# A change to a kernel

A Trainium2 kernel in Tile. Each change is traced through the code before it is run; then its result is given, and at the end why.

## The inputs

From the reference program:

~~~python
D_MODEL = 1024
BATCH = 1
SEQ = 512
DEPTH = 2
GRID_W = 64
CTX_LEN = 256
N_HEADS = 8
QK_NOPE = 64
QK_ROPE = 32
V_DIM = 64
Q_LORA = 256
KV_LORA = 128
ROPE_BASE = 10000.0
Q_BLOCK = 128
SGU_DIM = 256
SGU_HEADS = 4
CHUNK = 128
POOL_DIM = 256
POOL_WINDOWS = (2, 4, 8, 16)
N_POOL = len(POOL_WINDOWS)
POOL_GDIM = POOL_DIM // N_POOL
FOURIER_DIM = 256
FOURIER_HEADS = 4
ATTN_DIM = N_HEADS * V_DIM
MIX_DIM = ATTN_DIM + SGU_DIM + POOL_DIM + FOURIER_DIM
OFF_Q = 0
OFF_KV = OFF_Q + Q_LORA
OFF_KR = OFF_KV + KV_LORA
OFF_SGU = OFF_KR + QK_ROPE
OFF_POOL = OFF_SGU + 2 * SGU_DIM
OFF_FOURIER = OFF_POOL + POOL_DIM
IN_DIM = OFF_FOURIER + FOURIER_DIM
D_FF = ((8 * D_MODEL + 3 * 256 - 1) // (3 * 256)) * 256
LN_EPS = 1e-6
DEEPNORM_ALPHA = (2.0 * DEPTH) ** 0.25
DEEPNORM_BETA = (8.0 * DEPTH) ** -0.25
kernel_name = 'hybrid_parallel_mixer_dit'
~~~

The reference program's inputs, by name, type and shape:

~~~text
x: float32 [1, 512, 1024]
c: float32 [1, 1024]
ctx: float32 [1, 256, 1024]
c_ctx: float32 [1024]
w_mod: float32 [2, 1024, 6144]
b_mod: float32 [2, 6144]
w_in: float32 [2, 1024, 1440]
q_norm: float32 [2, 256]
w_uq: float32 [2, 256, 768]
kv_norm: float32 [2, 128]
w_uk: float32 [2, 128, 512]
w_uv: float32 [2, 128, 512]
sgu_ln_g: float32 [2, 256]
sgu_ln_b: float32 [2, 256]
w_spatial: float32 [2, 4, 128, 128]
b_spatial: float32 [2, 4, 128]
w_pool: float32 [2, 4, 64, 64]
pool_scale: float32 [2, 256]
w_fourier: float32 [2, 256, 256]
w_out: float32 [2, 1280, 1024]
ln1_g: float32 [2, 1024]
ln1_b: float32 [2, 1024]
w_ffn1: float32 [2, 1024, 2816]
w_ffn3: float32 [2, 1024, 2816]
w_ffn2: float32 [2, 2816, 1024]
ln2_g: float32 [2, 1024]
ln2_b: float32 [2, 1024]
~~~

## The kernel

This version passes the check below. Parts that the changes do not touch are left out, as marked.

~~~python
import math
from contextlib import ExitStack
import numpy as np
import concourse.bass as bass
import concourse.tile as tile
from concourse import mybir
from concourse.masks import make_identity
from concourse._compat import with_exitstack
F32 = mybir.dt.float32
F32R = mybir.dt.float32r
AF = mybir.ActivationFunctionType
ALU = mybir.AluOpType
AX = mybir.AxisListType.X
P = 128
D = 1024
KD = D // P
LX, LC = 512, 256
NTX, NTC = LX // P, LC // P
NT = NTX + NTC
LJ = LX + LC
NH = 8
DFF = 2816
NF = DFF // P
ALPHA = 4.0 ** 0.25
EPS = 1e-6
QSCALE = 96.0 ** -0.5
POOLW = (2, 4, 8, 16)
OA, OB, OD, OC = 0, 416, 928, 1184
NA, NB_, ND, NC_ = 416, 512, 256, 256
NAT = 448
UW = 1032
KO = (4, 5, 6, 7, 8, 9, 0, 1, 2, 3)
WW = 1032
PC, PX, PL = 8, 280, 800
FX, FC = LX // 2 + 2, LC // 2 + 2
def host_tables():
# ... lines 37 to 42 left out
    sgn = np.tile(np.repeat([-1.0, 1.0], 8), 2)
# ... lines 44 to 54 left out
    def dft(L):
        n = L // 2 + 2
        tt = np.arange(L)[:, None]
        k = np.arange(n)[None]
        a = 2 * np.pi * ((tt * k) % L) / L
        c, s = np.cos(a), np.sin(a)
        s[(2 * tt * k) % L == 0] = 0.0
        c[:, L // 2 + 1:] = 0.0
        s[:, L // 2:] = 0.0
        return np.stack([c, s], 1) / math.sqrt(L * 64.0)
    cnt = np.zeros((P, 2, 5, 8))
    e = np.arange(8)
    for gi, w in enumerate(POOLW):
# ... lines 68 to 80 left out
def hybrid_kernel(ctx: ExitStack, tc: tile.TileContext, out: bass.AP, g: dict):
    nc = tc.nc
    cp = ctx.enter_context(tc.tile_pool(name="cp", bufs=1))
    stp = ctx.enter_context(tc.tile_pool(name="stp", bufs=8))
    yp = ctx.enter_context(tc.tile_pool(name="yp", bufs=5))
    sp = ctx.enter_context(tc.tile_pool(name="sp", bufs=4))
    wp = ctx.enter_context(tc.tile_pool(name="wp", bufs=5))
    up = ctx.enter_context(tc.tile_pool(name="up", bufs=22))
    rvp = ctx.enter_context(tc.tile_pool(name="rvp", bufs=3))
    ps2 = ctx.enter_context(tc.tile_pool(name="ps2", bufs=2, space=bass.MemoryType.PSUM))
    ps1 = ctx.enter_context(tc.tile_pool(name="ps1", bufs=4, space=bass.MemoryType.PSUM))
    drp = ctx.enter_context(tc.tile_pool(name="drp", bufs=1, space=bass.MemoryType.DRAM))
    cnt = [0]
    def nm(s):
        cnt[0] += 1
        return f"{s}_{cnt[0]}"
    def U(dt=F32, n=UW):
        return up.tile([P, UW], dt, tag="U", name=nm("u"))[:, :n]
    def Y(n=512):
        return yp.tile([P, 512], F32, tag="Y", name=nm("y"))[:, :n]
    def ST(n):
        return stp.tile([P, 16], F32, tag="st", name=nm("st"))[:, :n]
    def BC():
        return U(n=D)
    def S4(n=UW):
        return sp.tile([P, UW], F32, tag="S4", name=nm("s4"))[:, :n]
    def W8():
        return wp.tile([P, 2, WW], F32R, tag="W8", name=nm("w8"))
    def PS():
        return ps1.tile([P, 512], F32, tag="S", name=nm("ps"))
    def PD():
        return ps2.tile([P, 2, 512], F32, tag="D", name=nm("pd"))
    scoped = [None]
    kT, ckvT = [], []
    def phase(kind):
        if scoped[0] is not None:
            scoped[0].__exit__(None, None, None)
            scoped[0] = None
        if kind is None:
            return
        scoped[0] = tc.tile_pool(name=nm(kind), bufs={"inp": 10, "att": 1, "ffn": 14}[kind], reuse_waits="tile")
        sc[0] = scoped[0].__enter__()
        if kind == "att":
            kT[:] = [sc[0].tile([P, 2, LJ], F32R, name=nm("kT")) for _ in range(3)]
            ckvT[:] = [sc[0].tile([P, 2, LJ], F32R, name=nm("ckvT"))]
    sc = [None]
    def I(dt=F32, n=UW):
        return sc[0].tile([P, UW], dt, tag="I", name=nm("i"))[:, :n]
    def FT(dt=F32, n=D):
        return sc[0].tile([P, UW], dt, tag="F", name=nm("f"))[:, :n]
    def E(dt=F32):
        return sc[0].tile([P, LJ], dt, tag="E", name=nm("e"), bufs=6)
    f = lambda ap: ap.bitcast(F32)
    A_ = nc.scalar
    V_ = nc.vector
    G_ = nc.gpsimd
    T_ = nc.tensor
    def split(hi, lo, src, eng=None):
        A_.copy(out=hi, in_=src)
        (eng or V_).tensor_tensor(out=lo, in0=src, in1=f(hi), op=ALU.subtract)
    def mm3(ps, lh, ll, rh, rl, start, stop):
        T_.matmul(ps, lhsT=ll, rhs=rh, start=start, stop=False)
        T_.matmul(ps, lhsT=lh, rhs=rl, start=False, stop=False)
        T_.matmul(ps, lhsT=lh, rhs=rh, start=False, stop=stop)
    WOFF = 100
    def wload(src, shape, gate=None):
        n = int(np.prod(shape))
        st = S4(n)
# ... lines 149 to 158 left out
    ident = cp.tile([P, P], F32, name="ident")
    make_identity(nc, ident)
    mhalf = cp.tile([P, 8], F32, name="mhalf")
    V_.memset(mhalf, -0.5)
    rq = cp.tile([P, LX], F32, name="rq")
    rk = cp.tile([P, 2, NTX, 32], F32, name="rk")
    cb = cp.tile([P, 2, P], F32, name="cb")
    ic = cp.tile([P, 2, 5, 8], F32, name="ic")
    modT = cp.tile([P, 2, 4, 2, KD], F32, name="modT")
    PV = cp.tile([P, 2, 41], F32, name="PV")
    sst = cp.tile([P, KD, 32], F32, name="sst")
    gd = drp.tile([2, 2, 2, D], F32, name="gd")
    xn = drp.tile([LX, D], F32, name="xn")
    xc = drp.tile([LC, D], F32, name="xc")
    rd = [[drp.tile([P, D], F32, name=f"rd{l}_{i}") for i in range(NT)] for l in range(2)]
    yd = [[drp.tile([P, LJ], F32, name=f"yd{l}_{i}") for i in range(NF)] for l in range(2)]
    bte = [cp.tile([P, 256], F32, name=f"bte{i}") for i in range(2)]
# ... lines 176 to 182 left out
    def params(l):
        pr = Y(P)
        r = 0
        for n, k in (("q_norm", 2), ("kv_norm", 1), ("ln1_g", 8), ("ln1_b", 8), ("ln2_g", 8), ("ln2_b", 8),
                     ("pool_scale", 2)):
            nc.sync.dma_start(out=pr[r:r + k], in_=g[n][l:l + 1, :].rearrange("o (k p) -> (o k) p", p=P))
            r += k
        nc.sync.dma_start(out=pr[r:r + 4], in_=g["b_spatial"][l])
        yield
        p = PS()
        T_.transpose(p[:, :41], pr[:41], ident[:41, :41])
        V_.tensor_copy(PV[:, l], p[:, :41])
    pv = lambda l, o, k: PV[:, l, o + k:o + k + 1]
    PQ, PKV, PG1, PB1, PG2, PB2, PPS, PBS = 0, 2, 3, 11, 19, 27, 35, 37
    def mods(l, types, c0, n, early=False, run_ahead=False, src_=None):
# ... lines 198 to 205 left out
        if early:
            for k in range(KD):
                w = U(n=4 * n)
                nc.sync.dma_start(out=w.rearrange("p (t c) -> p t c", t=2),
                                  in_=src[k, :, types[0]:types[0] + 2, c0:c0 + 2 * n])
                we.append([w[:, :2 * n], w[:, 2 * n:]])
            yield
        def wk(k):
            if early:
                return we[k]
            ws = []
            for ty in types:
                w = (src_ or S4)(n=2 * n)
                nc.sync.dma_start(out=w, in_=src[k, :, ty, c0:c0 + 2 * n])
                ws.append(w)
            return ws
        ps = None
# ... lines 223 to 225 left out
        ps = PS()
        for k in range(KD):
            ws = nx
            if not run_ahead:
                ws = wk(k) if k else nx
            for j in range(4):
                T_.matmul(ps[32 * j:32 * j + 32, :n], lhsT=sst[:, k, :], rhs=ws[j // 2][:, (j % 2) * n:(j % 2 + 1) * n],
                          start=(k == 0), stop=(k == KD - 1), tile_position=(0, 32 * j))
            if run_ahead and k < KD - 1:
                nx = wk(k + 1)
            yield
        m = Y(n)
        V_.tensor_tensor(out=m, in0=ps[:, :n], in1=bt, op=ALU.add)
        pt = None
        ni = n // P
        for i, ty in enumerate(types):
# ... lines 242 to 246 left out
            slot = {0: 0, 1: 1, 3: 2, 4: 3}[ty]
            if pt is None:
                pt = PS()
                for q in range(ni):
# ... lines 251 to 258 left out
    def run(gen):
        for _ in gen:
            pass
    filler = []
    def fill(n=1):
        while n and filler:
            try:
                next(filler[0])
                n -= 1
            except StopIteration:
                filler.pop(0)
    plan, ready, pos = [], {}, [0]
    def ahead(n):
        while pos[0] < min(n, len(plan)):
            key, thunk = plan[pos[0]]
            ready[key] = thunk()
            pos[0] += 1
    def getw(key, la=2):
        i = index[key]
        ahead(i + 1 + la)
        return ready.pop(key)
    index = {}
    def add(key, src, shape, gate=None):
        index[key] = len(plan)
        plan.append((key, lambda: wload(src, shape, gate)))
    def addraw(key, src, shape):
        def thunk():
            n = int(np.prod(shape))
            st = S4(n)
            nc.sync.dma_start(out=st.rearrange("p (a b) -> p a b", a=shape[0]), in_=src)
            return st
        index[key] = len(plan)
        plan.append((key, thunk))
    def fold(l, slot, s, pg, pb):
        ab = cp.tile([P, 2, KD], F32, name=nm("ab"))
        V_.tensor_tensor(out=ab[:, 0], in0=pg, in1=modT[:, l, slot + 1, s], op=ALU.mult)
        V_.tensor_tensor(out=ab[:, 1], in0=pb, in1=modT[:, l, slot + 1, s], op=ALU.mult)
        V_.tensor_tensor(out=ab[:, 1], in0=ab[:, 1], in1=modT[:, l, slot, s], op=ALU.add)
        return ab[:, 0], ab[:, 1]
    def to_hT(tiles, dst, Acol, Bcol, ks=range(KD)):
        n = len(tiles) * P
        for k in ks:
            ps = PS()
            for i, t in enumerate(tiles):
                T_.transpose(ps[:, i * P:(i + 1) * P], t[:, k * P:(k + 1) * P], ident)
            y = Y(n)
            A_.activation(out=y, in_=ps[:, :n], func=AF.Identity, scale=Acol[:, k:k + 1], bias=Bcol[:, k:k + 1])
            d = dst(k)
            split(d[:, 0], d[:, 1], y)
    def rstd(var, n, scale, out_):
        G_.tensor_scalar(out=out_, in0=var, scalar1=scale, scalar2=EPS, op0=ALU.mult, op1=ALU.add)
        G_.tensor_tensor(out=out_, in0=out_, in1=mhalf[:, :n], op=ALU.pow)
    def ln_stats(src, w):
        st = stp.tile([P, 4, 6], F32, tag="bn", name=nm("bn"))
        nch = (w + 511) // 512
        for i in range(nch):
            V_.bn_stats(out=st[:, i], in_=src[:, i * 512:min(w, (i + 1) * 512)])
        mv = ST(3)
        V_.bn_aggr(out=mv[:, 0:2], in_=st[:, :nch].rearrange("p a b -> p (a b)"))
        rstd(mv[:, 1:2], 1, 1.0, mv[:, 2:3])
        return mv
    def gates(l, which, s, src=None):
        t = (src or BC)()
        nc.sync.dma_start(out=t, in_=gd[l, which, s:s + 1, :].to_broadcast([P, D]))
        return t
    def lnbc(name, l, scale=None, src=None):
        t = (src or BC)()
        nc.sync.dma_start(out=t, in_=g[name][l:l + 1, :].to_broadcast([P, D]))
        if scale is not None:
            A_.mul(t, t, scale)
        return t
    class Stream:
        def __init__(self, s, l):
            self.s = s
            self.nt = NTX if s == 0 else NTC
            self.L = self.nt * P
            self.jt = NTC if s == 0 else 0
            self.off = self.jt * P
        def alloc(self, n, src=None):
            r = []
            if self.s == 0:
                for _ in range(n):
                    r.append((src or U)(F32R, 1024).rearrange("p (a b) -> p a b", a=2))
            else:
                for i in range(0, n, 2):
                    t = (src or U)(F32R, 1024).rearrange("p (k a b) -> p k a b", k=2, a=2)
                    r += [t[:, j] for j in range(min(2, n - i))]
            return r
    def inproj(l, groups, make_h):
        at = {}
# ... lines 349 to 352 left out
        for gi, grp in enumerate(groups):
            c0 = 0 if (l == 0 or grp[0][0].s == 0) else 256
            acc = []
            for i in range(0, len(grp), 2):
                if l == 1 or i < 4:
                    d = PD()
                    acc += [d[:, 0], d[:, 1]]
                else:
                    acc += [PS(), PS()]
            for k in range(KD):
                if k % 2 == 0:
                    w = getw(("A", l, gi, k), 1)
                if l == 0:
                    extras(k)
                make_h(k, grp)
                if l == 0 and k < 4:
                    fill(2)
                for (st, t), a in zip(grp, acc):
                    h = st.hT[k]
                    ts_ = slice(t * P, (t + 1) * P)
                    mm3(a[:, c0:NA], h[:, 0, ts_], h[:, 1, ts_], w[0][:, k % 2], w[1][:, k % 2], k == 0, k == KD - 1)
            if gi + 1 < len(groups):
                for k in range(NPRE):
                    make_h(k, groups[gi + 1])
            for i, ((st, t), ac) in enumerate(zip(grp, acc)):
                if i % 2 == 0:
                    u2 = U(n=2 * NAT).rearrange("p (a n) -> p a n", a=2)
                a = u2[:, i % 2]
                at[(st.s, t)] = a
                if i % 2:
                    A_.copy(out=a[:, c0:NA], in_=ac[:, c0:NA])
                else:
                    V_.tensor_copy(a[:, c0:NA], ac[:, c0:NA])
            ahead(index[("A", l, gi, 6)] + 3)
            if l == 0 and gi == 0:
                filler[:0] = later
            for st, t in grp:
                a = at[(st.s, t)]
                j = st.jt + t
                junk = Y(256)
                if c0 == 0:
                    A_.activation(out=junk, in_=a[:, 0:256], func=AF.Square, accum_out=ssq[:, j:j + 1])
                A_.activation(out=junk[:, :P], in_=a[:, 256:384], func=AF.Square, accum_out=ssq[:, 6 + j:7 + j])
            j0 = grp[0][0].jt + grp[0][1]
            j1 = j0 + len(grp)
            if len(grp) == NT:
                j0, j1 = 0, NT
            for i, n in ((0, 256), (6, 128)):
                G_.tensor_scalar(out=rs[:, i + j0:i + j1], in0=ssq[:, i + j0:i + j1], scalar1=1.0 / n, scalar2=EPS,
                                 op0=ALU.mult, op1=ALU.add)
                G_.tensor_tensor(out=rs[:, i + j0:i + j1], in0=rs[:, i + j0:i + j1], in1=mhalf[:, :j1 - j0], op=ALU.pow)
            for st, t in grp:
                a = at[(st.s, t)]
                j = st.jt + t
# ... lines 407 to 426 left out
        return at
    def chunk_b(l, streams):
        d0, d1 = PD(), PD()
        acc = {(0, 0): d0[:, 0], (0, 1): d0[:, 1], (0, 2): d1[:, 0], (0, 3): d1[:, 1]}
        if len(streams) > 1:
            for t in range(NTC):
                acc[(1, t)] = PS()
        for k in range(KD):
            if k % 2 == 0:
                w = getw(("B", l, k), 1)
            fill()
            for st in streams:
                for t in range(st.nt):
                    h = st.hT[k]
                    ts_ = slice(t * P, (t + 1) * P)
                    mm3(acc[(st.s, t)], h[:, 0, ts_], h[:, 1, ts_], w[0][:, k % 2], w[1][:, k % 2],
                        k == 0, k == KD - 1)
        sgb = Y().rearrange("p (a c) -> p a c", a=2)
        nc.sync.dma_start(out=sgb[:, 0], in_=g["sgu_ln_g"][l:l + 1, :].to_broadcast([P, 256]))
        nc.sync.dma_start(out=sgb[:, 1], in_=g["sgu_ln_b"][l:l + 1, :].to_broadcast([P, 256]))
        for st in streams:
            n = st.nt * 256
            v3 = lambda ap: ap.rearrange("p (n c) -> p n c", c=256)
# ... lines 450 to 456 left out
            for t in range(st.nt):
# ... lines 458 to 464 left out
                split(st.vn[0][:, t], st.vn[1][:, t], vy[:, t])
    def chunk_c(l, streams):
        ws = [getw(("C", l, 0), 0), getw(("C", l, 4), 0)]
        for st in streams[::-1]:
            n = st.nt * 256
            v3 = lambda ap: ap.rearrange("p (n c) -> p n c", c=256)
            if st.s == 0:
                st.f = v3(U(F32R, n)), v3(U(F32R, n))
            else:
                t = U(F32R, 2 * n)
                st.f = v3(t[:, :n]), v3(t[:, n:])
            fill()
            pd = PD().rearrange("p a b -> p (a b)")
            for t in range(st.nt):
                ts_ = slice(t * P, (t + 1) * P)
                for k in range(KD):
                    h = st.hT[k]
                    w = ws[k // 4]
                    mm3(pd[:, t * 256:(t + 1) * 256], h[:, 0, ts_], h[:, 1, ts_],
                        w[0][:, k % 4], w[1][:, k % 4], k == 0, k == KD - 1)
            v = lambda ap: ap.rearrange("p n c -> p (n c)")
            split(v(st.f[0]), v(st.f[1]), pd[:, :n])
    def chunk_d(l, streams):
        ws = [getw(("D", l, 0), 1), getw(("D", l, 4), 2)]
        pts = []
        for m in range(2):
            pt = I(n=PL)
            G_.memset(pt, 0.0)
            pts.append(pt)
            for st in streams:
                fill(2)
                ps = PS()
                ms = slice(m * P, (m + 1) * P)
                for k in range(KD):
                    h = st.hT[k]
                    w = ws[k // 4]
                    mm3(ps[:, :st.L], w[0][:, k % 4, ms], w[1][:, k % 4, ms], h[:, 0], h[:, 1], k == 0, k == KD - 1)
                o = PX if st.s == 0 else PC
                A_.copy(out=pt[:, o:o + st.L], in_=ps[:, :st.L])
        return pts
    def make_cq(st, at):
        st.cqT = st.alloc(2)
        for k in range(2):
            ps = PS()
            for t in range(st.nt):
                T_.transpose(ps[:, t * P:(t + 1) * P], at[(st.s, t)][:, k * P:(k + 1) * P], ident)
            split(st.cqT[k][:, 0], st.cqT[k][:, 1], ps[:, :st.L])
    def make_ckv(st, at):
        sl = slice(st.off, st.off + st.L)
        ps = PS()
        for t in range(st.nt):
            T_.transpose(ps[:, t * P:(t + 1) * P], at[(st.s, t)][:, 256:384], ident)
        split(ckvT[0][:, 0, sl], ckvT[0][:, 1, sl], ps[:, :st.L])
        ps = PS()
        for t in range(st.nt):
            T_.transpose(ps[:, t * P:(t + 1) * P], at[(st.s, t)][:, NAT - P:NAT], ident)
        split(kT[0][64:P, 0, sl], kT[0][64:P, 1, sl], ps[64:P, :st.L])
        for i in (1, 2):
            G_.tensor_copy(kT[i][64:P, :, sl], kT[0][64:P, :, sl])
    def qkv_weights(l):
# ... lines 525 to 527 left out
        V_.tensor_scalar(out=st4, in0=st4, scalar1=pv(l, PKV, 0), scalar2=None, op0=ALU.mult)
        wkv = W8()
        split(wkv[:, 0, :D], wkv[:, 1, :D], st4)
        wq = []
        for k in range(2):
# ... lines 533 to 536 left out
            V_.tensor_scalar(out=st4, in0=st4, scalar1=sc, scalar2=None, op0=ALU.mult)
            w = W8()
            sv = st4.rearrange("p (h c) -> p h c", h=NH)
            wv = [w[:, i, :D].rearrange("p (h c) -> p h c", h=NH) for i in range(2)]
            split(wv[0][:, :, 0:96], wv[1][:, :, 0:96], sv)
            for i in range(2):
                for d_, s_ in ((96, 72), (104, 64), (112, 88), (120, 80)):
                    G_.tensor_copy(wv[i][:, :, d_:d_ + 8], wv[i][:, :, s_:s_ + 8])
            wq.append(wv)
        return wkv, wq
    def values(wkv, vt, js):
        for j in js:
            ts_ = slice(j * P, (j + 1) * P)
            ps = PS()
            mm3(ps, ckvT[0][:, 0, ts_], ckvT[0][:, 1, ts_], wkv[:, 0, 512:D], wkv[:, 1, 512:D], True, True)
            v = U(F32R, 1024).rearrange("p (h a c) -> p h a c", h=NH, a=2)
            split(v[:, :, 0], v[:, :, 1], ps.rearrange("p (h c) -> p h c", h=NH))
            vt.append(v.rearrange("p h a c -> p h (a c)"))
    def make_k(hp, wkv, st):
        cs = slice(hp * P, (hp + 1) * P)
# ... lines 557 to 615 left out
        V_.reciprocal(out=rv[:, 2 * qp:2 * qp + 2, h % 2], in_=sm[:, 2:4])
# ... lines 617 to 636 left out
    def weigh(st, h, qp, pts, vt, pr):
        nk = NT if st.s == 0 else NTC
        av = PS()
        for k in range(nk):
            for a in (1, 0):
                T_.matmul(av[:, 0:256], lhsT=vt[k][:, h, :], rhs=pts[k // 2][:, a, (k % 2) * 256:(k % 2 + 1) * 256],
                          start=(k == 0 and a == 1), stop=(k == nk - 1 and a == 0))
        r0 = 64 * (h % 2)
        qs = slice(qp * 256, (qp + 1) * 256)
        y = Y(256)
        A_.copy(out=y[0:64], in_=av[64:128, 0:256])
        V_.tensor_tensor(out=pr[r0:r0 + 64, qs], in0=av[0:64, 0:256], in1=y[0:64], op=ALU.add)
    QE, ME, NPOOL = G_, G_, 1
    WCN = (9, 1, 1, 1, 1, 1, 1, 1)
    XPREP = 2
    LAGS = ((1, 2), (3, 4))
    def attention(st, vt, wkv, wq):
# ... lines 654 to 683 left out
        for i, (h, qp) in enumerate(steps):
            if h % 2 == 0 and qp == 0:
                rv[h // 2] = rvp.tile([P, NTX, 2], F32, tag="rv", name=nm("rv"))
# ... lines 687 to 697 left out
        for i in range(len(steps), len(steps) + lag):
# ... lines 699 to 702 left out
            yield
    def spatial(l, streams):
        ws4 = S4(512)
        nc.sync.dma_start(out=ws4.rearrange("p (g q) -> p g q", g=4), in_=g["w_spatial"][l].rearrange("g p q -> p g q"))
# ... lines 707 to 711 left out
        for st in streams:
            n = st.nt
            for gi in range(4):
                gs = slice(gi * 64, gi * 64 + 64)
                ws_ = slice(gi * P, (gi + 1) * P)
                ps = PS()
                o = ps[:, :n * 64].rearrange("p (n c) -> p n c", c=64)
                mm3(o, wT[:, 0, ws_], wT[:, 1, ws_], st.vn[0][:, :, gs], st.vn[1][:, :, gs], True, True)
                V_.scalar_tensor_tensor(out=st.u[:, :, gs], in0=o, scalar=pv(l, PBS, gi), in1=st.u[:, :, gs],
                                        op0=ALU.add, op1=ALU.mult)
            for m in range(2):
# ... lines 723 to 725 left out
                split(st.mix[4 + m][:, 0], st.mix[4 + m][:, 1], ps[:, :st.L])
    def pool_sums(l, streams, pts):
        both = len(streams) > 1
        lo = 0 if both else PX - 8
        dds = {}
        rng = slice(lo + 8, PL - 8)
        for m in range(2):
            p, a, b = pts[m], I(n=PL), I(n=PL)
            eng = V_ if m == 0 else G_
            def add(o, i0, s0, s1, e, rows=slice(0, P)):
                eng.tensor_tensor(out=o[rows, lo + e:PL - e], in0=i0[rows, lo + e - s0:PL - e - s0],
                                  in1=i0[rows, lo + e + s1:PL - e + s1], op=ALU.add)
# ... lines 738 to 747 left out
            V_.scalar_tensor_tensor(out=d[:, rng], in0=b[:, rng], scalar=ic[:, m, 4, 0:1], in1=p[:, rng],
                                    op0=ALU.mult, op1=ALU.subtract)
            for st in streams:
                for ct in (0, 2):
                    o = (PX if st.s == 0 else PC) + (0 if ct == 0 else st.L - 8)
                    e8 = slice(o, o + 8)
                    G_.tensor_tensor(out=d[:, e8], in0=b[:, e8], in1=ic[:, m, ct], op=ALU.mult)
                    G_.tensor_tensor(out=d[:, e8], in0=d[:, e8], in1=p[:, e8], op=ALU.subtract)
            for st in streams:
                o = PX if st.s == 0 else PC
                dd = st.alloc(1, I)[0]
# ... lines 759 to 761 left out
    def pool_proj(l, streams, dds):
        wst = Y(256)
        G_.memset(wst, 0.0)
        for gi in range(4):
            r = 64 * (gi % 2)
            nc.sync.dma_start(out=wst[r:r + 64, (gi // 2) * P + r:(gi // 2) * P + r + 64], in_=g["w_pool"][l, gi])
        wb = yp.tile([P, 512], F32R, tag="Y", name=nm("y")).rearrange("p (a n) -> p a n", a=2)
        split(wb[:, 0], wb[:, 1], wst)
        for m in range(2):
            for st in streams:
                dd = dds[(m, st.s)]
                ps = PS()
# ... lines 774 to 778 left out
    def fourier(l, streams):
        Z = {}
        for st in streams:
            F = FX if st.s == 0 else FC
            tab = g["t_fx"] if st.s == 0 else g["t_fc"]
            tw = []
            for t0 in range(0, st.nt, 2):
                tw.append(wload(tab[t0 * P:(t0 + 2) * P].rearrange("(a p) c n -> p a c n", p=P), (2, 2, F)))
            for m in range(2):
                ms = slice(m * P, (m + 1) * P)
# ... lines 789 to 800 left out
        nc.sync.dma_start(out=wf.rearrange("p (k n) -> p k n", k=2), in_=g["w_fourier"][l].rearrange("(k p) n -> p k n", p=P))
        gw = W8()
        for cs in range(2):
            ps = PS()
# ... lines 805 to 809 left out
        for st in streams:
            F = FX if st.s == 0 else FC
            st.mix[8:10] = st.alloc(2)
            for m in range(2):
# ... lines 814 to 823 left out
                H = st.L // 2
# ... lines 825 to 828 left out
    def res_ln1(l, st, t, acc, gbc, src):
        r = src()
        V_.tensor_tensor(out=r, in0=acc, in1=gbc, op=ALU.mult)
        return ln1(l, st, t, r)
    def ln1(l, st, t, r):
        run(ln1_steps(l, st, t, r))
        return r
    def ln1_steps(l, st, t, r):
        rows = slice(t * P, (t + 1) * P)
        bn = stp.tile([P, 4, 6], F32, tag="bn", name=nm("bn"))[:, :2]
# ... lines 839 to 850 left out
        V_.bn_aggr(out=mv[:, 0:2], in_=bn.rearrange("p a b -> p (a b)"))
        rstd(mv[:, 1:2], 1, 1.0, mv[:, 2:3])
        yield
        V_.tensor_scalar(out=r, in0=r, scalar1=mv[:, 0:1], scalar2=mv[:, 2:3], op0=ALU.subtract, op1=ALU.mult)
    def fold2(l, st):
        return fold(l, 2, st.s, PV[:, l, PG1:PG1 + 8], PV[:, l, PB1:PB1 + 8])
    def residual(n, bc):
        y = FT()
        G_.tensor_tensor(out=y, in0=n, in1=bc[0], op=ALU.mult)
        G_.tensor_tensor(out=y, in0=y, in1=bc[1], op=ALU.add)
        return y
    def wout_mm(l, st, gp):
        acc = [PD(), PD()]
        for k in KO:
            w = getw(("O", l, st.s, gp, k))
            for i in range(2):
                t = 2 * gp + i
                ts_ = slice(t * P, (t + 1) * P)
                for hf in range(2):
                    hs = slice(hf * 512, (hf + 1) * 512)
                    mm3(acc[i][:, hf], st.mix[k][:, 0, ts_], st.mix[k][:, 1, ts_], w[0][:, hs], w[1][:, hs],
                        k == KO[0], k == KO[-1])
        return [a.rearrange("p a b -> p (a b)") for a in acc]
    def wout_ctx(l, st):
        gbc = gates(l, 0, st.s)
        rs = [U(n=D) for _ in range(2)]
        for hf in range(2):
            hs = slice(hf * 512, (hf + 1) * 512)
            pd = PD()
            for k in KO[::2]:
                w = getw(("O", l, st.s, hf, k))
                for a in range(2):
                    m = st.mix[k + a]
                    for i in range(2):
                        ts_ = slice(i * P, (i + 1) * P)
                        mm3(pd[:, i], m[:, 0, ts_], m[:, 1, ts_], w[0][:, a], w[1][:, a], k + a == KO[0], k + a == KO[-1])
                yield
            for i in range(2):
                V_.tensor_tensor(out=rs[i][:, hs], in0=pd[:, i], in1=gbc[:, hs], op=ALU.mult)
            yield
        for i in range(2):
            for _ in ln1_steps(l, st, i, rs[i]):
                yield
            nc.sync.dma_start(out=xc[i * P:(i + 1) * P], in_=rs[i])
    NCONV, NLAST = 3, 4
    DVE_LN = ((1, 1), (2, 0), (2, 1))
    gbox = []
    def ffn_last(l, st, t, accs, ya, gb, bc, final, res, tail):
        nq, w = (4, 256) if tail else (2, 512)
        tt = None if final else FT()
        bn = stp.tile([P, 4, 6], F32, tag="bn", name=nm("bn"))[:, :nq]
        for q in range(nq):
            hs = slice(q * w, (q + 1) * w)
            ps = accs[q * w // 512][:, q * w % 512:q * w % 512 + w]
            if final:
                V_.tensor_tensor(out=ya[:, hs], in0=ps, in1=ya[:, hs], op=ALU.add)
            else:
                V_.tensor_tensor(out=tt[:, hs], in0=ps, in1=gb[:, hs], op=ALU.mult)
                V_.tensor_tensor(out=ya[:, hs], in0=ya[:, hs], in1=tt[:, hs], op=ALU.add)
            V_.bn_stats(out=bn[:, q], in_=ya[:, hs])
        mv = ST(4)
        V_.bn_aggr(out=mv[:, 0:2], in_=bn.rearrange("p a b -> p (a b)"))
        rstd(mv[:, 1:2], 1, 1.0, mv[:, 2:3])
        rows = slice(t * P, (t + 1) * P)
        if tail:
            for hf in range(2):
                hs = slice(hf * 512, (hf + 1) * 512)
                V_.scalar_tensor_tensor(out=ya[:, hs], in0=ya[:, hs], scalar=mv[:, 0:1], in1=bc[0][:, hs],
                                        op0=ALU.subtract, op1=ALU.mult)
            for hf in range(2):
                hs = slice(hf * 512, (hf + 1) * 512)
                V_.scalar_tensor_tensor(out=ya[:, hs], in0=ya[:, hs], scalar=mv[:, 2:3], in1=bc[1][:, hs],
                                        op0=ALU.mult, op1=ALU.add)
                nc.sync.dma_start(out=out[0, rows, hs], in_=ya[:, hs])
            return
        V_.scalar_tensor_tensor(out=mv[:, 3:4], in0=mv[:, 0:1], scalar=-1.0, in1=mv[:, 2:3],
                                op0=ALU.mult, op1=ALU.mult)
        if not final:
            A_.activation(out=ya, in_=ya, func=AF.Identity, scale=mv[:, 2:3], bias=mv[:, 3:4])
            if st.s == 0:
                q = FT()
                G_.tensor_tensor(out=q, in0=ya, in1=bc[0], op=ALU.mult)
                G_.tensor_tensor(out=q, in0=q, in1=bc[1], op=ALU.add)
                nc.sync.dma_start(out=xn[rows], in_=q)
            res[(st.s, t)] = ya
            return
        for hf in range(2):
            hs = slice(hf * 512, (hf + 1) * 512)
            if (t, hf) in DVE_LN:
                V_.scalar_tensor_tensor(out=ya[:, hs], in0=ya[:, hs], scalar=mv[:, 0:1], in1=bc[0][:, hs],
                                        op0=ALU.subtract, op1=ALU.mult)
                V_.scalar_tensor_tensor(out=ya[:, hs], in0=ya[:, hs], scalar=mv[:, 2:3], in1=bc[1][:, hs],
                                        op0=ALU.mult, op1=ALU.add)
                nc.sync.dma_start(out=out[0, rows, hs], in_=ya[:, hs])
                continue
            A_.activation(out=ya[:, hs], in_=ya[:, hs], func=AF.Identity, scale=mv[:, 2:3], bias=mv[:, 3:4])
            G_.tensor_tensor(out=ya[:, hs], in0=ya[:, hs], in1=bc[0][:, hs], op=ALU.mult)
            G_.tensor_tensor(out=ya[:, hs], in0=ya[:, hs], in1=bc[1][:, hs], op=ALU.add)
            nc.sync.dma_start(out=out[0, rows, hs], in_=ya[:, hs])
    def up_forms(l, ft):
        s1, s3 = getw(("1", l, ft), 2), getw(("3", l, ft), 2)
        lo, hi = slice(0, 512), slice(512, 1024)
        with tc.high_priority(offset=WOFF):
            wa = W8()
            split(wa[:, 0, :D], wa[:, 1, :D], s1)
            d = Y()
            V_.tensor_tensor(out=d, in0=s1[:, lo], in1=s3[:, lo], op=ALU.subtract)
            V_.tensor_tensor(out=s3[:, lo], in0=s3[:, lo], in1=s3[:, hi], op=ALU.add)
            wb = W8()
            split(wb[:, 0, :D], wb[:, 1, :D], s3)
            V_.tensor_tensor(out=s1[:, lo], in0=s3[:, lo], in1=s1[:, lo], op=ALU.subtract)
            V_.tensor_tensor(out=s1[:, hi], in0=s1[:, hi], in1=s1[:, lo], op=ALU.subtract)
            wc = W8()
            split(wc[:, 0, :D], wc[:, 1, :D], s1)
            wd = FT(F32R, D).rearrange("p (a n) -> p a n", a=2)
            split(wd[:, 0], wd[:, 1], d)
        f2 = lambda w, o: (w[:, 0, o:o + 512].rearrange("p (k f) -> p k f", k=4),
                           w[:, 1, o:o + 512].rearrange("p (k f) -> p k f", k=4))
        return dict(a11=f2(wa, 0), a12=f2(wa, 512), s1=f2(wb, 0), a22=f2(wb, 512), s2=f2(wc, 0), s4=f2(wc, 512),
                    s3=f2(wd, 0))
    def wout_ffn(l, streams, final, hook=None):
        X = streams[0]
        both = len(streams) > 1
        N = 384 if both else 256
        col = {(0, 0): 0, (0, 1): 128, (0, 2): N, (0, 3): N + 128, (1, 0): 256, (1, 1): N + 256}
        def pieces(n, src):
            r = []
            if both:
                return [src(F32R, 2 * N).rearrange("p (a b) -> p a b", a=2) for _ in range(n)]
            for i in range(0, n, 2):
                t = src(F32R, 4 * N).rearrange("p (k a b) -> p k a b", k=2, a=2)
                r += [t[:, 0], t[:, 1]]
            return r[:n]
        R, Y32 = [None, None], [None, None]
        def half(hv, xt, ct):
            R[hv] = pieces(KD, U)
            Y32[hv] = [FT(F32, 2 * N).rearrange("p (a b) -> p a b", a=2) for _ in range(4)]
            for k in range(KD):
                ps = PS()
                for i, t in enumerate(xt + ct):
# ... lines 991 to 997 left out
        def conv(hv, ft, w1, w3):
            p1, p3 = PS(), PS()
            for ps, w in ((p1, w1), (p3, w3)):
                for k in range(KD):
                    mm3(ps[:, :N], w[0][:, k], w[1][:, k], R[hv][k][:, 0], R[hv][k][:, 1], k == 0, k == KD - 1)
            y = Y(N)
            A_.activation(out=y, in_=p1[:, :N], func=AF.Silu)
            V_.tensor_tensor(out=y, in0=p3[:, :N], in1=y, op=ALU.mult)
            nc.sync.dma_start(out=yd[l][ft][:, hv * N:(hv + 1) * N], in_=y)
        def spool(st, t, n):
            nc.sync.dma_start(out=rd[l][st.jt + t], in_=n)
        gbc = gates(l, 0, 0, FT)
        a, b = fold2(l, X)
        acc = wout_mm(l, X, 0)
        n0 = [res_ln1(l, X, i, acc[i], gbc, FT) for i in range(2)]
        ns = []
        if both:
            C = streams[1]
            ac, bcc = fold2(l, C)
            for i in range(C.nt):
                n = FT()
                nc.sync.dma_start(out=n, in_=xc[i * P:(i + 1) * P])
                ns.append(n)
        half(0, n0, ns[:1])
        for i in range(2):
# ... lines 1023 to 1025 left out
        acc = wout_mm(l, X, 1)
        n1 = [res_ln1(l, X, 2 + i, acc[i], gbc, FT) for i in range(2)]
        w13 = []
        for ft in range(2):
            w13.append((getw(("1", l, ft), 1), getw(("3", l, ft), 1)))
        for ft in range(2):
            conv(0, ft, *w13[ft])
# ... lines 1033 to 1037 left out
        for ft in range(2):
            conv(1, ft, *w13[ft])
        for ft in range(2, NCONV):
            w13.append((getw(("1", l, ft), 1), getw(("3", l, ft), 1)))
            for hv in range(2):
                conv(hv, ft, *w13[ft])
        if both:
            TT = pieces(6, U) + pieces(6, FT)
        else:
            TT = pieces(12, U)
# ... lines 1048 to 1051 left out
                V_.tensor_tensor(out=o, in0=i0, in1=i1, op=ALU.subtract)
                split(t[k][:, 0], t[k][:, 1], o)
        B11, B21, B22 = R[0][0:4], R[0][4:8], R[1][4:8]
        def prod(ps, A, B, first, last=False):
            for k in range(4):
                for i, (u, v) in enumerate(((1, 0), (0, 1), (0, 0))):
                    T_.matmul(ps, lhsT=A[u][:, k], rhs=B[k][:, v], start=first and k == 0 and i == 0,
                              stop=last and k == 3 and i == 2, skip_group_check=True)
        passes = [[(X, t) for t in range(4)]] if final else [[(C, 0), (C, 1), (X, 0)], [(X, 1), (X, 2), (X, 3)]]
        def feat(pi, ft):
            tiles = passes[pi]
            n = len(tiles) * P
            y = Y(n)
            i = 0
            while i < len(tiles):
                st, t = tiles[i]
                c, m = col[(st.s, t)], 1
                while i + m < len(tiles) and col[(tiles[i + m][0].s, tiles[i + m][1])] == c + m * P:
                    m += 1
                nc.sync.dma_start(out=y[:, i * P:(i + m) * P], in_=yd[l][ft][:, c:c + m * P])
                i += m
            w2 = getw(("2", l, pi, ft), 1)
            d = U(F32R, 2 * n).rearrange("p (a b) -> p a b", a=2)
            split(d[:, 0], d[:, 1], y)
            return d, w2
        def unit(ft, w):
            pd = PD()
            A, Bk = pd[:, 0, :N], pd[:, 1, :N]
            ps = PS()[:, :N]
            sa = FT(F32, 2 * N).rearrange("p (a b) -> p a b", a=2)
            su = FT(F32, 2 * N).rearrange("p (a b) -> p a b", a=2)
            prod(A, w["a11"], B11, True)
            A_.copy(out=sa[:, 0], in_=A)
            prod(ps, w["a12"], B21, True, True)
            V_.tensor_tensor(out=sa[:, 0], in0=sa[:, 0], in1=ps, op=ALU.add)
            A_.activation(out=sa[:, 0], in_=sa[:, 0], func=AF.Silu)
            yield
            prod(A, w["s2"], T2, False)
            A_.copy(out=su[:, 0], in_=A)
            yield
            prod(Bk, w["s3"], T3, True)
            prod(A, w["s1"], T1, False)
            A_.copy(out=su[:, 1], in_=A)
            V_.tensor_tensor(out=su[:, 1], in0=su[:, 1], in1=Bk, op=ALU.add)
            yield
            prod(A, w["s4"], B22, False, True)
            A_.activation(out=sa[:, 1], in_=A, func=AF.Silu)
            V_.tensor_tensor(out=sa[:, 1], in0=sa[:, 1], in1=su[:, 1], op=ALU.mult)
            yield
            prod(Bk, w["a22"], T4, False, True)
            V_.tensor_tensor(out=su[:, 0], in0=su[:, 0], in1=Bk, op=ALU.add)
            V_.tensor_tensor(out=sa[:, 0], in0=sa[:, 0], in1=su[:, 0], op=ALU.mult)
            yield
            nc.sync.dma_start(out=yd[l][ft][:, :2 * N], in_=sa.rearrange("p a b -> p (a b)"))
        prev, old = None, None
        wn = up_forms(l, NCONV)
        gb = {}
        for ft in range(NCONV, NF):
            if ft == NF - 4:
                gb = {st.s: gates(l, 1, st.s, FT) for st in streams}
                if final:
                    gbox.append(gb[0])
            cur = unit(ft, wn)
            next(cur)
            if ft + 1 < NF:
                wn = up_forms(l, ft + 1)
            if prev:
                next(prev)
            next(cur)
            if prev:
                next(prev)
            next(cur)
            if prev:
                run(prev)
            prev = cur
        first = feat(0, 0)
        run(prev)
        lb = (lnbc("ln2_g", l, None, FT), lnbc("ln2_b", l, None, FT)) if final else \
            (lnbc("ln2_g", l, ALPHA, FT), lnbc("ln2_b", l, ALPHA, FT))
        bc = lnbc("ln1_g", l, ALPHA, FT), lnbc("ln1_b", l, ALPHA, FT)
        if not final:
            filler.extend([mods(1, (0, 1), 0, 512, run_ahead=True, src_=U), mods(1, (2, 3), 0, 512, run_ahead=True, src_=U),
                           mods(1, (4, 5), 0, 512)])
        res = {}
        nx = first
        for pi, tiles in enumerate(passes):
            accs, ya = [], []
            for c in "sdds" if final else ("dds" if pi == 0 else "sdd"):
                if c == "d":
                    pd = PD()
                    accs.append([pd[:, 0], pd[:, 1]])
                else:
                    accs.append([PS(), PS()])
            def mm(i, fts, ds):
                for hf in range(2):
                    hs = slice(hf * 512, (hf + 1) * 512)
                    for ft, (d, w2) in zip(fts, ds):
                        mm3(accs[i][hf], d[:, 0, i * P:(i + 1) * P], d[:, 1, i * P:(i + 1) * P], w2[0][:, hs],
                            w2[1][:, hs], ft == 0, ft == NF - 1)
            for ft in range(NF - NLAST):
                d = nx
                if ft + 1 < NF - NLAST:
                    nx = feat(pi, ft + 1)
                for i in range(len(tiles)):
                    mm(i, [ft], [d])
                if not final and (pi == 0 or ft < 6):
                    fill(1)
                if hook and pi and ft == 6:
                    hook(res, 0)
                if ft == 8:
                    for st, t in tiles:
                        y = FT()
                        nc.sync.dma_start(out=y, in_=rd[l][st.jt + t])
                        G_.tensor_tensor(out=y, in0=y, in1=bc[0], op=ALU.mult)
                        G_.tensor_tensor(out=y, in0=y, in1=bc[1], op=ALU.add)
                        ya.append(y)
            fts = list(range(NF - NLAST, NF))
            ds = [feat(pi, ft) for ft in fts]
            for i, (st, t) in enumerate(tiles):
                mm(i, fts, ds)
                if i == len(tiles) - 1 and pi + 1 < len(passes):
                    nx = feat(pi + 1, 0)
                ffn_last(l, st, t, accs[i], ya[i], gb[st.s], lb, final, res, final and i == len(tiles) - 1)
                if hook and pi and i == 1:
                    hook(res, 1)
        return res
    X, C = Stream(0, 0), Stream(1, 0)
    allg = [(X, t) for t in range(NTX)] + [(C, t) for t in range(NTC)]
    agroups = [[allg], [allg[4:6], allg[0:2], allg[2:4]]]
    for l in range(2):
        wi = g["w_in"][l]
        rows = lambda k, n, c, m, src=wi: src[k * P:(k + n) * P, c:c + m].rearrange("(a p) n -> p a n", p=P)
        for gi, grp in enumerate(agroups[l]):
            c0 = 0 if (l == 0 or grp[0][0].s == 0) else 256
            for k in range(0, KD, 2):
                add(("A", l, gi, k), rows(k, 2, OA + c0, NA - c0), (2, NA - c0))
        for k in range(0, KD, 2):
            add(("B", l, k), rows(k, 2, OB, NB_), (2, NB_))
        for c, o in (("D", OD), ("C", OC)):
            for k in range(0, KD, 4):
                add((c, l, k), rows(k, 4, o, 256), (4, 256))
        for st in ([C, X] if l == 0 else [X]):
            if st is C:
                for hf in range(2):
                    for k in KO[::2]:
                        add(("O", l, 1, hf, k), rows(k, 2, hf * 512, 512, g["w_out"][l]), (2, 512))
                continue
            for gp in range(st.nt // 2):
                for k in KO:
                    add(("O", l, st.s, gp, k), g["w_out"][l][k * P:(k + 1) * P, :], (D,))
        for ft in range(NF):
            for n in ("1", "3"):
                src = g["w_ffn" + n][l][:, ft * P:(ft + 1) * P].rearrange("(k p) f -> p k f", p=P)
                if ft < NCONV:
                    add((n, l, ft), src, (KD, P))
                else:
                    addraw((n, l, ft), src, (KD, P))
        for pi in range(2 if l == 0 else 1):
            for ft in range(NF):
                add(("2", l, pi, ft), g["w_ffn2"][l][ft * P:(ft + 1) * P, :], (D,), gbox if l == 1 else None)
    phase("inp")
    toks = {(st.s, t): I(n=D) for st, t in allg}
    def xload(hf, grp):
        for st, t in grp:
            nc.sync.dma_start(out=toks[(st.s, t)][:, hf * 512:(hf + 1) * 512],
                              in_=g["x" if st.s == 0 else "ctx"][0, t * P:(t + 1) * P, hf * 512:(hf + 1) * 512])
    xload(0, allg[:4])
    ma = mods(0, (0, 1), 0, 256, early=True)
    next(ma)
    ahead(2)
    mb = mods(0, (0, 1), 512, 256, early=True)
    xload(0, allg[4:])
    next(mb)
    xload(1, allg)
    run(ma)
    filler.append(mb)
    later = [mods(0, (2, 3), 0, 512), mods(0, (4, 5), 0, 512)]
    pars = [params(0), params(1)]
    AB = {}
    made = set()
    NPRE = 2
    def make_h(k, grp):
        if (k, grp[0]) in made:
            return
        made.add((k, grp[0]))
        for st in (X, C):
            ts_ = [t for s_, t in grp if s_ is st]
            if not ts_:
                continue
            if len(st.hT) <= k:
                st.hT += st.alloc(1 if st.s == 0 else 2)
            sl = slice(ts_[0] * P, (ts_[-1] + 1) * P)
            to_hT([toks[(st.s, t)] for t in ts_], lambda kk: st.hT[kk][:, :, sl], *AB[st.s], ks=[k])
    def extras(k):
        if k == 4:
            fill(1)
        if k == 6:
            for t, n in ((rq, "t_rq"), (rk, "t_rk"), (cb, "t_cb"), (ic, "t_cnt")):
                nc.sync.dma_start(out=t, in_=g[n])
            for p in pars:
                next(p)
    def hook(res, i):
        grp = HOOK[i]
        if not AB:
            while len(filler) > 2:
                fill(1)
            for s_ in (C, X):
                made.clear()
                AB[s_.s] = fold(1, 0, s_.s, PV[:, 0, PG2:PG2 + 8], PV[:, 0, PB2:PB2 + 8])
                s_.hT = []
        toks.update(res)
        for k in range(KD):
            make_h(k, grp)
    HOOK = [allg[4:6], allg[0:2]]
    for st in (X, C):
        st.hT = []
    AB.update({st.s: (modT[:, 0, 1, st.s], modT[:, 0, 0, st.s]) for st in (X, C)})
    for l in range(2):
        last = l == 1
        streams = [X, C]
        act = streams if l == 0 else [X]
        for st in act:
            st.mix = [None] * 10
        at = inproj(l, agroups[l], make_h)
        if l == 0:
            for p in pars:
                run(p)
        if l == 1:
            phase("inp")
        chunk_b(l, act)
        pts = chunk_d(l, act)
        dds = pool_sums(l, act, pts)
        ahead(index[("C", l, 4)] + 1)
        for st in act:
            st.mix[4:6] = st.alloc(2)
        spatial(l, act)
        for st in act:
# ... lines 1289 to 1297 left out
        chunk_c(l, act)
        fill(99)
        if l == 0:
            make_cq(C, at)
# ... lines 1302 to 1338 left out
        AB.clear()
        toks.update(wout_ffn(l, act, last, None if last else hook))
    phase(None)
_INS = ['x', 'c', 'ctx', 'c_ctx', 'w_mod', 'b_mod', 'w_in', 'q_norm', 'w_uq', 'kv_norm', 'w_uk', 'w_uv',
        'sgu_ln_g', 'sgu_ln_b', 'w_spatial', 'b_spatial', 'w_pool', 'pool_scale', 'w_fourier', 'w_out',
        'ln1_g', 'ln1_b', 'w_ffn1', 'w_ffn3', 'w_ffn2', 'ln2_g', 'ln2_b']
def kernel(**inputs):
    import concourse.bacc as _bacc
# ... lines 1347 to 1350 left out
    for name in _INS + list(tabs):
        a = np.ascontiguousarray(tabs[name] if name in tabs else inputs[name])
        arrays[f"in_{name}_dram"] = a
        args[name] = nc.dram_tensor(f"in_{name}_dram", a.shape, mybir.dt.from_np(a.dtype), kind="ExternalInput").ap()
    out = nc.dram_tensor("out_0_dram", (1, LX, D), F32, kind="ExternalOutput").ap()
# ... lines 1356 to 1360 left out
~~~

## The check

Each version is built for the chip and then run in the instruction-level simulator with its race detector on. The run must end, and the outputs must be finite and agree with the reference within bounds. A version can fail by a data race, a semaphore race, a deadlock, NaN or inf, wrong values, a read of memory that it has not written, or a refusal by the build. The simulator fills memory that was never written with NaN and refuses most reads of bytes that still belong to an earlier tile. Tile gives a tile its slot at its first write; tiles of one tag take their slots in the order in which the code first writes them, while other ready work may be reordered; a deadlock over slots is found when the kernel is built.

## Change 1, to the kernel above

~~~diff
--- before.py
+++ after.py
@@ -371,8 +371,7 @@
                     h = st.hT[k]
                     ts_ = slice(t * P, (t + 1) * P)
                     mm3(a[:, c0:NA], h[:, 0, ts_], h[:, 1, ts_], w[0][:, k % 2], w[1][:, k % 2], k == 0, k == KD - 1)
-            if gi + 1 < len(groups):
-                for k in range(NPRE):
+                if gi + 1 < len(groups):
                     make_h(k, groups[gi + 1])
             for i, ((st, t), ac) in enumerate(zip(grp, acc)):
                 if i % 2 == 0:
@@ -894,7 +893,6 @@
             nc.sync.dma_start(out=xc[i * P:(i + 1) * P], in_=rs[i])
     NCONV, NLAST = 3, 4
     DVE_LN = ((1, 1), (2, 0), (2, 1))
-    gbox = []
     def ffn_last(l, st, t, accs, ya, gb, bc, final, res, tail):
         nq, w = (4, 256) if tail else (2, 512)
         tt = None if final else FT()
@@ -1070,7 +1068,12 @@
                     m += 1
                 nc.sync.dma_start(out=y[:, i * P:(i + m) * P], in_=yd[l][ft][:, c:c + m * P])
                 i += m
-            w2 = getw(("2", l, pi, ft), 1)
+            s2 = getw(("2", l, pi, ft), 2)
+            w2 = W8()
+            if final:
+                V_.tensor_tensor(out=s2, in0=s2, in1=gb[0], op=ALU.mult)
+            split(w2[:, 0, :D], w2[:, 1, :D], s2)
+            w2 = w2[:, 0, :D], w2[:, 1, :D]
             d = U(F32R, 2 * n).rearrange("p (a b) -> p a b", a=2)
             split(d[:, 0], d[:, 1], y)
             return d, w2
@@ -1108,9 +1111,7 @@
         gb = {}
         for ft in range(NCONV, NF):
             if ft == NF - 4:
-                gb = {st.s: gates(l, 1, st.s, FT) for st in streams}
-                if final:
-                    gbox.append(gb[0])
+                gb.update({st.s: gates(l, 1, st.s, FT) for st in streams})
             cur = unit(ft, wn)
             next(cur)
             if ft + 1 < NF:
@@ -1154,10 +1155,11 @@
                     nx = feat(pi, ft + 1)
                 for i in range(len(tiles)):
                     mm(i, [ft], [d])
-                if not final and (pi == 0 or ft < 6):
-                    fill(1)
-                if hook and pi and ft == 6:
-                    hook(res, 0)
+                if hook:
+                    if len(filler) > 1:
+                        fill(1)
+                    if pi and 5 <= ft < 5 + KD:
+                        hook(res, ft - 5)
                 if ft == 8:
                     for st, t in tiles:
                         y = FT()
@@ -1172,8 +1174,6 @@
                 if i == len(tiles) - 1 and pi + 1 < len(passes):
                     nx = feat(pi + 1, 0)
                 ffn_last(l, st, t, accs[i], ya[i], gb[st.s], lb, final, res, final and i == len(tiles) - 1)
-                if hook and pi and i == 1:
-                    hook(res, 1)
         return res
     X, C = Stream(0, 0), Stream(1, 0)
     allg = [(X, t) for t in range(NTX)] + [(C, t) for t in range(NTC)]
@@ -1208,7 +1208,7 @@
                     addraw((n, l, ft), src, (KD, P))
         for pi in range(2 if l == 0 else 1):
             for ft in range(NF):
-                add(("2", l, pi, ft), g["w_ffn2"][l][ft * P:(ft + 1) * P, :], (D,), gbox if l == 1 else None)
+                addraw(("2", l, pi, ft), g["w_ffn2"][l][ft * P:(ft + 1) * P, :].rearrange("p (a n) -> p a n", a=2), (2, 512))
     phase("inp")
     toks = {(st.s, t): I(n=D) for st, t in allg}
     def xload(hf, grp):
@@ -1229,13 +1229,10 @@
     pars = [params(0), params(1)]
     AB = {}
     made = set()
-    NPRE = 2
     def make_h(k, grp):
-        if (k, grp[0]) in made:
-            return
-        made.add((k, grp[0]))
         for st in (X, C):
-            ts_ = [t for s_, t in grp if s_ is st]
+            ts_ = [t for s_, t in grp if s_ is st and (k, s_.s, t) not in made]
+            made.update((k, st.s, t) for t in ts_)
             if not ts_:
                 continue
             if len(st.hT) <= k:
@@ -1250,19 +1247,16 @@
                 nc.sync.dma_start(out=t, in_=g[n])
             for p in pars:
                 next(p)
-    def hook(res, i):
-        grp = HOOK[i]
+    def hook(res, k):
         if not AB:
-            while len(filler) > 2:
+            while len(filler) > 1:
                 fill(1)
             for s_ in (C, X):
                 made.clear()
                 AB[s_.s] = fold(1, 0, s_.s, PV[:, 0, PG2:PG2 + 8], PV[:, 0, PB2:PB2 + 8])
                 s_.hT = []
         toks.update(res)
-        for k in range(KD):
-            make_h(k, grp)
-    HOOK = [allg[4:6], allg[0:2]]
+        make_h(k, allg[4:6] + allg[0:1])
     for st in (X, C):
         st.hT = []
     AB.update({st.s: (modT[:, 0, 1, st.s], modT[:, 0, 0, st.s]) for st in (X, C)})
~~~

### Trace

1. The hunks, in order.
- `inproj`: `make_h(k, groups[gi + 1])` moves inside the k loop, for all 8 k instead of 2. It touches tags "U", "S" and "Y".
- `gbox` is removed.
- `feat`: `w_ffn2` arrives raw in an "S4" tile (4 slots) with lookahead 2. It is gated on DVE when `final` and split into a "W8" tile (5 slots).
- `gb.update` replaces the rebinding of `gb`.
- Pass loop: the `fill` condition is new, and `hook(res, ft - 5)` runs for ft 5..12 of pass 1.
- `hook(res, 1)` is removed.
- The plan uses `addraw` with shape (2, 512).
- `make_h` keys `made` per (k, stream, tile).
- `hook` drains fillers down to 1 and builds hT for C0, C1 and X0.

`wload`, `mods`, `inproj` and the main loop are partly left out.

2. Shapes. `addraw` gives `S4(1024)` viewed as [P, 2, 512], and the source row is D = 1024 wide with the same view, so the shapes match. `w2[0][:, hs]` indexes `w2[:, 0, :D]`, which `split` writes whole. The ACT copy and DVE subtract on SBUF have the form `up_forms` already uses on raw tiles. `gb[0]` is loaded at ft = 18, before `first = feat(0, 0)`. The final `ffn_last` adds `ps` without a gate, so the gate is applied exactly once.

3. Does "S4" run out? `getw(..., 2)` holds the current tile and two ahead, so 3 slots. `unit(21)` needs no S4 tile, because `up_forms(l, 21)` already ran. The first two fillers use `src_=U`.
- Pass 0 has 18 fill chances, and pass 1 has 5 more before the hook drains the rest.
- `len(filler) > 1` stops filling once only `mods(1, (4, 5))` is left. That generator uses S4 and does not start during the FFN.
- At the end of layer 0 the lookahead reaches ("A", 1, 0, 0) and ("A", 1, 0, 2), as the old lookahead reached the first of these.

At most 3 of the 4 slots are held in the printed code.

4. "W8" in the last block: `ds = [feat(pi, ft) for ft in fts]` holds 4 tiles until the last `mm(i, fts, ds)`.
- Pass 0: `nx = feat(pi + 1, 0)` comes after that last `mm`.
- Layer 0, pass 1: `getw(("2",0,1,20), 2)` reaches A(1,0,0), and ft = 21 reaches A(1,0,2). If each takes one W8 tile, the write order is w18, w19, A0, w20, A2, w21. That gives six live tiles for five slots, since A0 and A2 are read only in layer 1's `inproj`, after `mm` needs w21.

5. Checking the order in step 4 against the index arithmetic. Let ft = 21 have plan index n. `ahead(i + 1 + la)` runs entries below i + 3.
- ft = 18 (i = n−3) runs up to n−1.
- ft = 19 runs up to n.
- ft = 20 (i = n−1) runs up to n+1, which is A(1,0,0).
- ft = 21 runs up to n+2, which is A(1,0,2).

`getw` comes before `w2 = W8()` in `feat`, so the order w18, w19, A0, w20, A2, w21 stands.

In the old code the "2" entries went through `wload` with lookahead 1. That order was w18..w21 plus A0, five tiles, exactly `bufs=5` if `wload` allocates from "W8". The A weights have 2×160 elements per half in group 0 of layer 1, which fits `WW`. The allocation line of `wload` is left out.

6. What must happen for w21 to get a slot, given one W8 tile per `wload`.
- w18, w19 and w20 are released only after `mm(2, fts, ds)`.
- `mm(0, fts, ds)` issues, for hf = 0, ft 18, 19, 20, 21 in that order.
- w18 is still read by hf = 1 and by tiles 1 and 2. Those matmuls read w18 and their own d and accumulate into other banks, so they do not depend on w21 through data.
- Tile may reorder ready work, so all reads of w18 (3 tiles × 2 halves) can be scheduled before any matmul on w21. Within each accumulator, ft 18 precedes ft 21.

The slot of w18 can therefore be freed, and step 4's count forces a reordering rather than a cycle. It closes only by that reordering.

7. PSUM "S" (4 slots) with the hook. Pass 1 is "sdd", so `accs[0]` holds 2 S tiles. `to_hT` takes one `PS()` at a time and releases it after the activation. `mods` holds `ps` and then `pt`, which with the two accumulators makes 3. Pass 0 is "dds" with the same count. In layer 1's `inproj` the accumulators are `PD()` only, two groups deep.

8. Data for the hook. `res` after pass 0 holds (1,0), (1,1) and (0,0), exactly the tiles of `allg[4:6] + allg[0:1]`. `AB` is empty through `AB.clear()` and is folded after the first two fillers finish.
- For k = 0..7, X allocates `hT[k]` and writes columns 0:128. C allocates two views on even k.
- In layer 1, group 0 is C and is already made. `make_h(k, groups[1])` makes X1 only, columns 128:256.
- Group 1 then makes X2 and X3 per k.
- `toks` for X1..X3 come from `toks.update(wout_ffn(...))`.

Every column of `hT[k]` is written before `mm3` reads it. In layer 0 there is one group, and the new key behaves like the old one.

9. "U" (22 slots). After ft = 12, hT holds 8 + 4 = 12 tiles. The four `d` tiles of the last block make 16. R and TT are finished once the units end. The old code also reached 12 hT tiles through `hook(res, 1)`. During pass 0 the fillers take two U tiles per step with run-ahead, four at most.

10. "F" (14 slots). Some `toks` tiles stay live into layer 1's `inproj`, and `phase("inp")` follows it, as before. X0 is now consumed earlier, and X2/X3 are consumed during group 1 rather than group 2. No F tile is added.

11. The last filler. `mods(1, (4, 5))` previously may have started in pass 1 for ft < 6. Now it starts in layer 1's `chunk_b` through `fill()` and ends before `fill(99)`, and so before `fold2` and `gates(1, 1, ...)` read its results. In `chunk_b` layer 1 uses only `PD` accumulators, so S is free. `getw(("B", ...), 1)` shares S4 with two `mods` tiles per step, each released by its matmuls.

12. Weighing. Values, shapes and written-before-read order hold in steps 2, 8 and 11, and Tile supplies the semaphores. The riskiest place is the sixth W8 tile at the end of layer 0. The `split` for w21 waits for a slot while the ft = 21 matmuls wait for it. The loop `for ft, (d, w2) in zip(fts, ds)` closes this, since no read of w18 depends on w21. A build-time slot deadlock remains the main alternative; the forecast is a pass.

Verdict before the run: it passes the check (chance of passing: 58 in 100).

### Result

The version deadlocked.

~~~text
DeadlockException: Deadlock detected!
Tile w8_1368_8652 (needed by I-8653, InstTensorCopy from kernel.py::139) is waiting for a slot of tag 'W8' of pool 'wp' (bufs=5); all of that tag's slots are held by w8_1354_8613, w8_1358_8624, w8_1362_8634, w8_1363_8638, w8_1367_8648.
Tile s4_1408_8902 (needed by I-8904, InstDMACopy from kernel.py::153) is waiting for a slot of tag 'S4' of pool 'sp' (bufs=4); all of that tag's slots are held by s4_1357_8622, s4_1389_8812, s4_1395_8841, s4_1401_8870.
Tile pd_1384_8787 (needed by I-8788, InstMatmult from kernel.py::142) is waiting for a slot of tag 'D' of pool 'ps2' (bufs=2); all of that tag's slots are held by pd_1227_7933, pd_1228_7934.
If the tiles on a line above must be live at the same time, raise bufs= for their tag or give some of them another tag.
  line 1350, in kernel: with tile.TileContext(nc, schedule_with_timeline_sim=True) as tc:
~~~

## Trying a fix

Step 4 found it. The five `W8` holders w8_1354, 1358, 1362, 1363, 1367 are w18, w19, A0, w20, A2; w8_1368 is w21, and s4_1357 its raw tile. The run did not achieve step 6's reordering. Lookahead 2 in `feat` must stop inside the block.

~~~diff
--- before.py
+++ after.py
@@ -1069,5 +1069,5 @@
                 nc.sync.dma_start(out=y[:, i * P:(i + m) * P], in_=yd[l][ft][:, c:c + m * P])
                 i += m
-            s2 = getw(("2", l, pi, ft), 2)
+            s2 = getw(("2", l, pi, ft), min(2, NF - 1 - ft))
             w2 = W8()
             if final:
~~~

At ft = 20 the lookahead becomes 1 and at ft = 21 it becomes 0, so A0 and A2 are written after w21. The last block then holds four `W8` tiles for five slots, and `S4` holds no more than before. The waits on s4_1408 and pd_1384 belong to layer 1's `inproj` and should follow. The risk is a hidden second fault where the last `mods` generator now starts in `chunk_b`; its counts appear to fit. Chance of passing: 84 in 100.

The patched version passed the check.

The run confirms that the `W8` wait is gone, with the `S4` and `D` waits that followed it, and shows no second fault; the patched version was not run on a chip. The patch cures the fault for the check. It gives up the early load of A0 and the reach from pass 0 into pass 1. The try's "must stop inside the block" is stricter than the count asks: with only A2 held back until after w21, the block would hold w18 to w21 and A0, five `W8` tiles for five slots. The forecast's "now starts in `chunk_b`" is false: `fill` already takes that generator's first step during the FFN.

## Why change 1 failed

The rule, from the message: tiles of one tag that must be live together have to fit `bufs`. Before the change, lookahead 1 kept this block at five `W8` tiles for five slots.

w18 to w20 were not released before w21 needed a slot. The message does not name what kept their last reads back. A0 and A2 could not make room either. Layer 1's `inproj` reads them, and its accumulator pd_1384 waits for a `D` slot, while this block's accumulators pd_1227 and pd_1228 hold both.

On a chip. The build stops while the instructions are being ordered, so no program exists and nothing reaches a chip.

The trace in hindsight. Steps 4 and 5 counted correctly: "six live tiles for five slots". Step 6 discarded the count: "all reads of w18 (3 tiles × 2 halves) can be scheduled before any matmul on w21", and step 12 called that closed.

It assumed that Tile would lift the hf = 1 matmuls over the blocked hf = 0 ones. No printed line forces that, and the run did not bring it about. In `mm` the loop `for hf in range(2)` is outermost, so in written order w21 is read before the last read of w18.

Step 3 has a miscount: pass 1 offers 6 fill chances (ft 0..5) before the first hook call, not 5. Its "At most 3 of the 4 slots" is low as well: `up_forms` holds `s1` and `s3` with two entries ahead, which is four. Step 3's "does not start during the FFN" and step 11's "Now it starts in layer 1's `chunk_b`" are also false: `fill` pops a finished generator without lowering `n`, so the call that ends the second filler also takes the first step of `mods(1, (4, 5))`. None of these slips caused the failure, and the patched version passed with the code they concern unchanged.

To carry over. When a prefetch lookahead grows, count each tag's live tiles in written order where the plan crosses into the next stage's entries. If the count exceeds `bufs` and the extra tiles are read only after the blocked one, a build deadlock is likely unless the reads of a held tile can all be scheduled first; here a possible reordering did not close it.
